# A change to a kernel

A Trainium2 kernel in raw Bass. Each change is traced through the code before it is run; then its result is given, and at the end why.

## The inputs

From the reference program:

~~~python
D_MODEL = 1024
BATCH = 1
SEQ = 256
DEPTH = 1
CTX_LEN = 256
GRID_W = 64
EPS = 1e-6
N_MOD = 9
D_FF = 2816
M_HEADS = 4
M_HD = 128
M_W = M_HEADS * M_HD
CONV_W = 3
CHUNK = 128
POOL_WINDOWS = (2, 4, 8, 16)
POOL_GROUPS = len(POOL_WINDOWS)
POOL_W = 512
POOL_GW = POOL_W // POOL_GROUPS
MIX_W = M_W + POOL_W
M_COLS = 3 * M_W + 4 * M_HEADS
IN_COLS = M_COLS + POOL_W
DEPTH_2 = 2
CHUNK_2 = 64
Q_BLOCK = 128
N_BRANCHES = 3
BRANCH_WIDTH = 512
SB_HEADS = 8
SB_HEAD_DIM = BRANCH_WIDTH // SB_HEADS
CONV_CHANNELS = BRANCH_WIDTH
CONV_WIDTH = 31
GLA_HEADS = 4
GLA_KEY_DIM = BRANCH_WIDTH // 2
GLA_VALUE_DIM = BRANCH_WIDTH
GLA_HEAD_K = GLA_KEY_DIM // GLA_HEADS
GLA_HEAD_V = GLA_VALUE_DIM // GLA_HEADS
GLA_GATE_RANK = 16
GLA_GATE_TAU = 16.0
NORM_EPS = 1e-6
IN_WIDTHS = (
    BRANCH_WIDTH, BRANCH_WIDTH, BRANCH_WIDTH,
    2 * CONV_CHANNELS,
    GLA_KEY_DIM, GLA_KEY_DIM, GLA_VALUE_DIM,
    GLA_VALUE_DIM,
    GLA_GATE_RANK,
    N_BRANCHES * D_MODEL,
)
def setup_inputs(seed=0):
    out = dict(first_inputs(seed))
    for name, value in second_inputs(seed + 1).items():
        if name != "x":
            out[name + "_2"] = value
    return out
def setup_inputs(seed=0):
    import zlib
    import numpy as np
    out = dict(_drawn_inputs(seed))
    spreads = {}
    factors = {'conv_b': 3.141,
     'i_bias': 6.059,
     'head_norm': 2.898,
     'conv_ln_b_2': 5.466,
     'gla_b_alpha_2': 8.0}
    for name, (base, spread) in spreads.items():
        noise = np.random.default_rng([zlib.crc32(name.encode()), seed]).standard_normal(out[name].shape)
        drawn = base * np.exp(spread * noise) if base else spread * noise
        out[name] = __import__('jax').numpy.asarray(drawn.astype(out[name].dtype))
    for name, factor in factors.items():
        out[name] = (out[name] * factor).astype(out[name].dtype)
    return out
~~~

## The kernel

This version passes the check below. Parts that the changes do not touch are left out, as marked.

~~~python
from contextlib import ExitStack
import numpy as np
import concourse.bass as bass
from concourse import mybir
F32 = mybir.dt.float32
F32R = mybir.dt.float32r
ALU = mybir.AluOpType
ACT = mybir.ActivationFunctionType
AX = mybir.AxisListType.X
D, T, FF = 1024, 256, 2816
EPS = 1e-6
NEG = -1e30
# ... lines 13 to 18 stand in the diff
                  ("cw2", 248), ("cb2", 8), ("lng", 8), ("lnb", 8)):
    CV[_name] = _at
    _at += _n
NCOL = _at
RB = {"post1": 0, "post2": 3072, "hn": 9216, "gn": 9728}
NROW = 9728 + 1024
def constants():
# ... lines 26 to 35 left out
    sg = np.zeros((16, 128), np.float32)
# ... lines 37 to 47 left out
    for g, win in enumerate((2, 4, 8, 16)):
        lo, hi = win // 2, win - 1 - win // 2
# ... lines 50 to 61 left out
MODS = (0, 2, 1, 3, 4, 5, 6, 7, 8, 9, 12, 13, 10, 11, 14, 15, 16, 17)
# ... lines 63 to 68 left out
class Tables:
    def __init__(self, I):
        self.I = I
        self.units, self.subs, self.spent = [], [], []
        self.bank, self.uses, self.turn = {}, [0] * 8, 0
# ... lines 74 to 76 left out
        self.slot, self.due, self.before, self.holder = [], [], [], [None] * NSPL
        self.ring, self.guard, self.once = range(4), {}, set()
        self.walk()
    def place(self):
# ... lines 81 to 83 left out
        if s in self.guard:
            kind, key, due, _ = self.guard.pop(s)
# ... lines 86 to 98 left out
    def widen(self, slots, kind, key, at=None, once=False):
        at = len(self.subs) if at is None else at
# ... lines 101 to 109 left out
    def take(self, *key, bank=None):
        b = self.turn % 8 if bank is None else bank
        self.bank[key] = (b, self.uses[b])
        self.uses[b] += 1
        if bank is None:
            self.turn += 1
# ... lines 116 to 124 left out
    def product(self, key, banks, loads):
        for i in range(banks):
            self.take(*key, i)
        self.first[key] = q0 = len(self.subs)
        loads()
        for q in range(q0, len(self.subs) - 1):
            self.inner += 1
            self.spent.append((None, self.inner))
        b, n = self.bank[(*key, banks - 1)]
        self.spent.append((b, n + 1))
# ... lines 135 to 202 left out
    def walk(self):
        I = self.I
# ... lines 205 to 231 left out
        at = len(self.subs)
# ... lines 233 to 256 left out
        for at in range(0, 22, 4):
# ... lines 258 to 320 left out
    def mixer(self, l):
        w = self.I["w_in_2"][l]
        put = lambda name, banks, c, width: self.product((name, l), banks, lambda: self.cols(w, c, width))
        gate = lambda c: put(f"gate{c}", 2, 4112 + 512 * c, 512)
        n = 0
        def steps(count):
            nonlocal n
            for n in range(n, n + count):
                if 2 <= n < 10 and (n - 2) % 4 == 0:
                    self.take("bo", l, (n - 2) // 4)
                if n < 8:
                    self.take("sc", l, n)
            n += 1
# ... lines 334 to 341 left out
        put("sv", 2, 1024, 512)
        put("lr", 1, 4096, 128)
# ... lines 344 to 370 stand in the diff
        self.widen((4, 5, 6, 7, 8), "bank", ("br", l, 1, 1, 1))
        for half in range(2):
            for i in range(2):
                self.take("mg", l, i, half)
        for half in range(2):
            self.product(("wo2", l, half), 2, lambda: self.cols(self.I["w_out_2"][l], half * 512, 512))
        self.widen((18, 19, 20, 21, 22), "bank", ("mg", l, 1, 1), self.first["wo2", l, 0], True)
        self.shape("sh", 3 + 2 * l, 0)
class Memory:
    def __init__(self, nc, stack, I, out):
        self.nc, self.I, self.out = nc, I, out
        self.t = Tables(I)
        sem = lambda n: stack.enter_context(nc.semaphore(n))
        self.raw_in = [sem(f"raw_in{i}") for i in range(NRAW)]
        self.whi_done, self.wlo_done, self.wsub_spent = sem("whi_done"), sem("wlo_done"), sem("wsub_spent")
        self.full = [sem(f"bank_full{i}") for i in range(8)]
        self.free = [sem(f"bank_free{i}") for i in range(8)]
        self.dve, self.act = sem("dve_step"), sem("act_step")
        self.pair_hi, self.xt_done = sem("pair_hi_done"), sem("xt_half_done")
        self.rows_done, self.sil_done, self.sumsq, self.rstd, self.normed, self.x_new = (sem(n) for n in (
            "rows_done", "silu_done", "sumsq_done", "rstd_done", "normed_done", "x_half_new"))
        self.ld_cols, self.ld_ident, self.ld_x, self.ld_ctx, self.ld_sel = (sem(f"ld_{n}") for n in ("cols", "ident", "x", "ctx", "sel"))
        self.ld_gp, self.ld_gate, self.ld_ml, self.ld_mlm, self.ld_pm, self.ld_post, self.ld_mix = (
            sem(f"ld_{n}") for n in ("gp", "gate", "ml", "mlm", "pm", "post", "mix"))
        self.ld_bmod = [sem(f"ld_bmod{i}") for i in range(2)]
        self.c_silu, self.mod_half = sem("c_silu_done"), sem("mod_half_read")
        self.hid_done, self.lf_log, self.st_end, self.st_exp, self.po_dve, self.po_act, self.to_done = (
            sem(n) for n in ("hidden_done", "lf_log_done", "state_end_done", "state_exp_done", "po_dve_done", "po_act_done", "to_done"))
        self.conv1, self.u_done, self.qt_done, self.kv_done, self.e_done, self.qs_done = (
            sem(n) for n in ("conv1_done", "u_done", "qt_done", "kv_done", "e_exp_done", "qs_done"))
        self.pool_mid, self.dt_done, self.mt_done, self.hsq_done, self.hm_done = (
# ... lines 402 to 409 stand in the diff
        self.psum = [stack.enter_context(nc.psum_tensor(f"bank{i}", [128, 512], F32)) for i in range(8)]
        self.low = (nc.sbuf_base + 63) // 32 * 32
        self.high = nc.sbuf_usable_end // 32 * 32 - 32
        self.place()
    def at(self, off, name, shape, dt=F32):
        size = (4 * int(np.prod(shape[1:])) + 31) // 32 * 32
        assert off + size <= self.high, (name, off, size, self.high)
        return self.nc.alloc_sbuf_tensor_at(name, shape, dt, offset=off), off + size
    def place(self):
# ... lines 419 to 427 left out
        self.junk, o = self.at(o, "junk", [128, D])
# ... lines 429 to 432 left out
        self.xTh, o = self.at(xt, "xTh", [128, 8, 256], F32R)
        self.xTl, mid = self.at(o, "xTl", [128, 8, 256], F32R)
# ... lines 435 to 440 stand in the diff
        self.xc, o = self.at(xt + 32768, "xc", [128, 2, D])
        self.gp, o = self.at(o, "gp", [128, 2, D])
# ... lines 443 to 451 left out
        gate = xt + 45056
        self.split_slot(7, gate + 4096)
        self.split_slot(8, gate + 12288)
        self.gate, rest = self.at(gate, "gate", [128, 6, 2, 512])
# ... lines 456 to 550 left out
    def place_mixer(self, o):
        self.stk, o = self.at(o, "stk", [128, 642])
        self.gn, o = self.at(o, "gn", [128, 512])
        self.wa, o = self.at(o, "wa", [17, 256])
        self.lr, o = self.at(o, "lr", [17, 256])
        self.gq, o = self.at(o, "gq", [128, 2, 256])
        self.gk, o = self.at(o, "gk", [128, 2, 256])
        self.gr, o = self.at(o, "gr", [128, 2, 512])
        self.hst2, o = self.at(o, "hst2", [128, 4, 8])
        self.gv, o = self.at(o, "gv", [128, 2, 512])
        self.uC, o = self.at(o, "uC", [128, 4, 286])
        self.sg, q = self.at(o, "sg", [128, 4, 256])
        self.qT, o = self.at(q, "qT", [128, 4, 256])
        self.kT, o = self.at(o, "kT", [128, 4, 256])
# ... lines 565 to 574 stand in the diff
    def __init__(self, m, e):
        for u, sources in enumerate(m.t.units):
            if u - NRAW in m.t.mod_read:
                nb, half, count = m.t.mod_read[u - NRAW]
# ... lines 579 to 581 left out
                else:
                    e.wait_ge(m.mod_half, count)
# ... lines 584 to 597 left out
class Pool:
    def __init__(self, m, e):
        I, t = m.I, m.t
        bias = lambda k: I["b_mod"][0:1, MODS[k] * 512:MODS[k] * 512 + 512].partition_broadcast(2)
# ... lines 602 to 645 left out
class Tensor:
# ... lines 647 to 658 left out
    def bank(self, *key):
        b, n = self.t.bank[key]
        if n:
            self.e.wait_ge(self.m.free[b], n)
        return self.m.psum[b], self.m.full[b]
    def evacuated(self, *key):
        b, n = self.t.bank[key]
        self.e.wait_ge(self.m.free[b], n + 1)
    def mm(self, o, lhsT, rhs, start, stop):
        return self.e.matmul(o, lhsT, rhs, start=start, stop=stop, skip_group_check=True)
# ... lines 669 to 672 left out
    def product(self, keys, xT, n, nsub, kk, width, need, lead=0, tail=0, hooks={}, between={}, each=None, order=None):
        m, e = self.m, self.e
        hi, lo = xT
# ... lines 676 to 711 left out
    def product_w(self, key, xT, ntok, nsub, kk, width, each=None, between={}, need={}):
        m, e = self.m, self.e
        hi, lo = xT
        q0 = self.t.first[key]
        nf, per = width // 128, 512 // ntok
# ... lines 717 to 740 left out
        bank, full = self.bank(*key, half)
# ... lines 742 to 764 left out
    def own(self, s, i):
        if s in (0, 2):
            self.e.wait_ge(self.m.xt_done, self.ready[i] - (s == 0))
# ... lines 768 to 773 left out
        bank, full = self.bank("mod", nb)
# ... lines 775 to 788 left out
        row = m.modr[:, n % 2, :]
# ... lines 790 to 804 left out
        bank, full = self.bank("turn", f, g, 0)
# ... lines 806 to 809 left out
    def spread(self, f):
        m = self.m
        self.e.wait_ge(m.rows_done, f - 1)
        bank, full = self.bank("rows", f)
        for i in range(2):
            ins = self.mm(bank[:, i * 128:i * 128 + 128], m.wide[:, i, :], m.ident[:, :], i == 0, i == 1)
        ins.then_inc(full, 1)
    def ffn(self, f, xT, shape, ahead, lead, tail, spots):
        m, e = self.m, self.e
        hTh, hTl, htok, _, _ = m.ffn[min(f, 2)]
# ... lines 820 to 842 left out
    def hidden(self, f, xT, beside=None, tail=0, hooks={}, between={}):
# ... lines 844 to 858 left out
        cT, xT = (m.cTh, m.cTl), (m.xTh, m.xTl)
# ... lines 860 to 893 left out
        bank, full = self.bank("kt", i)
# ... lines 895 to 935 left out
    def latent(self):
        m, e = self.m, self.e
        xT = (m.xTh, m.xTl)
# ... lines 939 to 964 left out
        bank, full = self.bank("TO", "x")
# ... lines 966 to 968 left out
        bank, full = self.bank("AO")
# ... lines 970 to 1005 left out
        bank, full = self.bank("AV", k)
# ... lines 1007 to 1014 left out
    def heads(self, l, M, count):
        m, e = self.m, self.e
        e.wait_ge(m.hm_done, count)
        for h in range(2):
            bank, full = self.bank("ho", l, h)
            for c in range(2):
                for i in range(2):
                    ins = e.transpose(bank[:, c * 256 + i * 128:c * 256 + i * 128 + 128],
                                      M[:, i, (2 * h + c) * 128:(2 * h + c + 1) * 128], m.ident[:, :])
            ins.then_inc(full, 1)
    def mixer(self, l):
        m, e = self.m, self.e
        xT = (m.xTh, m.xTl)
# ... lines 1028 to 1031 left out
        self.product_w(("sq", l), xT, 256, 4, 2, 512)
        self.product_w(("sk", l), xT, 256, 4, 2, 512)
        self.product([("sv", l)], xT, 2, 4, 2, 512, self.idle)
        self.product_w(("lr", l), xT, 256, 1, 8, 128)
        self.product_w(("gq", l), xT, 256, 2, 4, 256)
        self.product([("gvr", l)], xT, 2, 4, 2, 512, self.idle)
# ... lines 1038 to 1043 stand in the diff
            pr = slice(off, off + 64)
            self.evacuated("sc", l, h)
            if h % 4 == 0:
# ... lines 1047 to 1050 left out
            bank, cs, hc = m.psum[b], (hp % 2) * 256, slice(h * 64, h * 64 + 64)
# ... lines 1052 to 1062 left out
        def scores(h):
            hp, off = h // 2, (h % 2) * 64
            pr = slice(off, off + 64)
# ... lines 1066 to 1071 left out
            self.mm(bank[:, 256:384], m.ident[:, :], m.stk[:, 0:128], False, False).then_inc(full, 1)
        def each():
            n = step[0]
            step[0] += 1
            if 2 <= n < 10:
                values(n - 2)
            if 1 <= n < 9:
# ... lines 1079 to 1135 stand in the diff
                    if g == 0:
                        self.evacuated("bo", l, 0)
                        self.evacuated("bo", l, 1)
                    elif g == 2:
                        self.evacuated("ho", l, 0)
                        self.evacuated("ho", l, 1)
                    else:
                        e.wait_ge(m.bt_done, 4 * (l + 1))
# ... lines 1144 to 1165 left out
class Scalar:
# ... lines 1167 to 1169 left out
        self.new, self.st = [0] * 4, [None] * 4
# ... lines 1171 to 1179 left out
    def own(self):
        self.na += 1
        self.e.wait_ge(self.m.act, self.na)
# ... lines 1183 to 1205 left out
    def stream(self, nsub, lead=0, spot=1, before=None, between={}, each=None):
        if lead:
            ahead = self.used + self.pending
            self.force(ahead + min(lead, spot + 2))
            before()
            self.force(ahead + lead)
            for _ in range(self.pending + lead):
                self.use()
            self.pending = 0
        for u in range(lead, nsub):
            self.force(self.used + 1)
            self.use()
            if u in between:
                between[u]()
            if each:
                each()
    def filled(self, *key):
        b, n = self.t.bank[key]
        self.e.wait_ge(self.m.full[b], n + 1)
        return self.m.psum[b], self.m.free[b]
    def evacuated(self, *key):
        b, n = self.t.bank[key]
        self.e.wait_ge(self.m.free[b], n + 1)
# ... lines 1229 to 1239 left out
    def shift(self, key, half, j, s, xTh, i):
        m, e = self.m, self.e
        sc, sh, k = m.gcol[:, j, s, :], m.modc[:, j, 0, s, :], 4 * half
        bank, free = self.filled(*key, half)
        full = m.fullb[:, self.n.half % 2, :].rearrange("p (c n) -> p c n", c=4)
        if self.n.half >= 2:
            e.wait_ge(m.xt_done, self.n.half - 1)
        for c in range(4):
            ins = e.activation(full[:, c, :], bank[:, c * 128:c * 128 + 128], ACT.Identity,
                               scale=sc[:, k + c:k + c + 1], bias=sh[:, k + c:k + c + 1])
# ... lines 1250 to 1271 left out
        st = self.stat()
# ... lines 1273 to 1276 left out
        e.activation(z, x, ACT.Copy, scale=st[:, 2:3]).then_inc(m.normed, 1)
# ... lines 1278 to 1280 left out
        bank, _ = self.filled("turn", f, g, 0)
        self.hi(hTh[:, 2 * g:2 * g + 2, :].rearrange("p c n -> p (c n)"), bank[:, :])
    def gate(self, f, g, sil, rs=None):
        m, e = self.m, self.e
        for i in range(2):
            bank, _ = self.filled("up", f, g, i)
            e.activation(sil[:, 2 * g + i, :], bank[:, 0:256], ACT.Silu, scale=1.0 if rs is None else rs[:, i:i + 1]).then_inc(m.sil_done, 1)
    def ffn(self, f, scaled, renorm, ahead, lead, tail, spots, pre=5, more=7):
        m, e = self.m, self.e
        hTh, _, _, hx, sil = m.ffn[min(f, 2)]
# ... lines 1291 to 1303 left out
        self.stream(8, lead=lead, spot=spots[0], before=before)
# ... lines 1305 to 1331 left out
    def last(self, nsub, keys, renorm, ahead, tail, pre, more, late=False):
        m, e = self.m, self.e
        st = [self.stat() for _ in range(2)]
# ... lines 1335 to 1364 left out
        bank, free = self.filled("up", f, g, 0)
# ... lines 1366 to 1393 left out
        st = [self.stat() for _ in range(2)]
# ... lines 1395 to 1429 left out
        e.activation(t1, t1, ACT.Exp, scale=-1.0).then_inc(m.act, 1)
        self.own()
        e.activation(t1, t1, ACT.Ln, bias=1.0).then_inc(m.lf_log, 1)
# ... lines 1433 to 1463 left out
    def latent(self):
        m, e = self.m, self.e
        self.stream(8, lead=6, spot=5, before=lambda: self.shape(("sh1", 1), 1, 0, m.xTh))
# ... lines 1467 to 1470 left out
        self.stream(4, between={3: lambda: self.log_gates("x", m.Rx)})
        self.columns("x", m.uPx)
        self.stream(4, between={1: self.latent_conv, 3: self.decays})
# ... lines 1474 to 1476 left out
        for h in range(4):
            bank, _ = self.filled("qk", h)
# ... lines 1479 to 1485 left out
        for k in range(8):
            row = k // 4 * 32 + k % 4
            bank, _ = self.filled("E", k)
# ... lines 1489 to 1501 left out
        for h in range(2):
            bank, _ = self.filled("ho", "ml", h)
            self.hi(m.xTh[:, 2 * h:2 * h + 2, :].rearrange("p c n -> p (c n)"), bank[:, :])
    def decays(self):
        m, e = self.m, self.e
        w, cm = m.Rx[:, 5, :], m.Rx[:, 6, :]
        e.wait_ge(m.st_end, 1)
        e.activation(m.mst[:, 9:12], m.mst[:, 9:12], ACT.Exp).then_inc(m.st_exp, 1)
        e.wait_ge(m.po_dve, 2)
        e.activation(m.PO[:, 3, :], m.PO[:, 3, :], ACT.Exp, scale=-1.0)
        for c in range(2):
            cs = slice(c * 128, c * 128 + 128)
            e.activation(m.PO[:, 1, cs], cm[:, cs], ACT.Exp, scale=-1.0, bias=m.mst[:, 2 + c:3 + c])
            ins = e.activation(m.PO[:, 5, cs], w[:, cs], ACT.Exp, bias=m.mst[:, 7 + c:8 + c])
        ins.then_inc(m.po_act, 1)
# ... lines 1517 to 1521 left out
    def mixer(self, l):
# ... lines 1523 to 1525 left out
        def evac(o, func, *key, scale=1.0, cols=slice(0, 512)):
            bank, free = self.filled(*key)
            e.activation(o, bank[:, cols], func, scale=scale).then_inc(free, 1)
        self.stream(8, lead=8, spot=7, before=before)
# ... lines 1530 to 1537 left out
        for name, o, scale in (("sq", m.qT, 64.0 ** -0.5), ("sk", m.kT, 1.0)):
# ... lines 1539 to 1546 left out
        evac(m.gq[:, :, :].rearrange("p c n -> p (c n)"), ACT.Copy, "gq", l, 0, scale=64.0 ** -0.5)
        self.stream(4)
        for i in range(2):
            e.wait_ge(m.gv_done, 2 * l + i + 1)
            evac(m.gr[:, i, 0:256], ACT.Silu, "gvr", l, i, cols=slice(256, 512))
        self.stream(2)
# ... lines 1553 to 1558 stand in the diff
                bank, _ = self.filled("bo", l, h // 4)
                hp = h // 2
                self.hi(m.bT[0][0][:, hp - 1:hp + 1, :].rearrange("p c n -> p (c n)"), bank[:, :])
        def sticks(h):
            e.wait_ge(m.stick_mm, 8 * l + h + 1)
            b, n = self.t.bank["sc", l, h]
            e.activation(m.ex[:, h % 2, :], m.psum[b][:, 0:384], ACT.Exp).then_inc(m.free[b], 1)
        def scores(h):
            bank, _ = self.filled("sc", l, h)
# ... lines 1568 to 1572 left out
            e.activation(x, bank[:, 0:384], ACT.Abs).then_inc(m.act, 1)
            self.own()
            e.activation(x, x, ACT.Exp, scale=-1.0).then_inc(m.act, 1)
            self.own()
            e.activation(x, x, ACT.Ln, bias=1.0).then_inc(m.ln_done, 1)
        def each():
# ... lines 1579 to 1585 left out
                scores(n)
        self.stream(4, each=each)
# ... lines 1588 to 1633 stand in the diff
            e.wait_ge(m.cvn_done, 4 * l + c + 1)
            e.activation(y[:, c, :], y[:, c, :], ACT.Silu, scale=m.cols[:, a:a + 1], bias=m.cols[:, b:b + 1]).then_inc(m.act, 1)
            self.own()
            self.hi(m.bT[1][0][:, c, :], y[:, c, :])
# ... lines 1638 to 1640 left out
        for half in range(2):
            for i in range(2):
                bank, _ = self.filled("mg", l, i, half)
                self.hi(m.xTh[:, 4 * half:4 * half + 4, i * 128:i * 128 + 128], bank[:, :].rearrange("p (c n) -> p c n", c=4))
        self.last(4, [[("wo2", l, half, i) for i in range(2)] for half in range(2)], False, lambda: self.shape_x(("sh", 3 + 2 * l, 0)), TAIL, 7, 7, late=True)
class Vector:
# ... lines 1647 to 1660 left out
    def step(self):
        self.nv += 1
        return self.nv
    def own(self):
        self.e.wait_ge(self.m.dve, self.step())
# ... lines 1666 to 1680 left out
    def stream(self, nsub, lead=0, spot=1, before=None, between={}, each=None):
        if lead:
            ahead = self.used + self.pending
            self.force(ahead + min(lead, spot + 2))
            before()
            self.force(ahead + lead)
            for _ in range(self.pending + lead):
                self.use()
            self.pending = 0
        for u in range(lead, nsub):
            self.force(self.used + 1)
            self.use()
            if u in between:
                between[u]()
            if each:
                each()
    def filled(self, *key):
        b, n = self.t.bank[key]
        self.e.wait_ge(self.m.full[b], n + 1)
        return self.m.psum[b], self.m.free[b]
    def evacuated(self, *key):
        b, n = self.t.bank[key]
        self.e.wait_ge(self.m.free[b], n + 1)
    def held(self, *key):
        b, _ = self.t.bank[key]
        return self.m.psum[b], self.m.free[b]
# ... lines 1707 to 1712 left out
    def lo(self, dst, src, hi):
        self.n.pair += 1
        self.e.wait_ge(self.m.pair_hi, self.n.pair)
        return self.e.tensor_tensor(dst, src, hi.bitcast(F32), ALU.subtract)
    def rsqrt(self, y, h, u, done):
        m, e = self.m, self.e
        I32 = mybir.dt.int32
        e.tensor_scalar(y.bitcast(I32), h.bitcast(I32), 1, None, ALU.logical_shift_right).then_inc(m.dve, 1)
        self.own()
        e.tensor_scalar(y.bitcast(I32), y.bitcast(I32), -1.0, float(0x5f3759df - 2 ** 22 - 2 ** 31), ALU.mult, ALU.add).then_inc(m.dve, 1)
        for n in range(3):
            self.own()
            if y.shape[-1] == 1:
                e.scalar_tensor_tensor(out=u, in0=y, scalar=h, in1=y, op0=ALU.mult, op1=ALU.mult).then_inc(m.dve, 1)
            else:
                e.tensor_tensor(u, y, y, ALU.mult).then_inc(m.dve, 1)
                self.own()
                e.tensor_tensor(u, u, h, ALU.mult).then_inc(m.dve, 1)
            self.own()
            ins = e.scalar_tensor_tensor(out=y, in0=u, scalar=-1.5, in1=y, op0=ALU.add, op1=ALU.mult)
            ins.then_inc(m.dve if n < 2 or done is None else done, 1)
        if done is None:
            self.own()
    def normalize(self):
        m, e = self.m, self.e
        st = self.stat()
# ... lines 1739 to 1769 left out
        bank, free = self.filled("mod", nb)
# ... lines 1771 to 1799 left out
        bank, free = self.held("turn", f, g, 0)
        o = [h[:, 2 * g:2 * g + 2, :].rearrange("p c n -> p (c n)") for h in (hTh, hTl)]
        self.lo(o[1], bank[:, :], o[0]).then_inc(free, 1)
    def gate(self, f, g, sil, htok):
        m, e = self.m, self.e
        for i in range(2):
            self.n.sil += 1
            e.wait_ge(m.sil_done, self.n.sil)
            bank, free = self.held("up", f, g, i)
            e.tensor_tensor(htok[:, 2 * g + i, :], sil[:, 2 * g + i, :], bank[:, 256:512], ALU.mult).then_inc(free, 1)
# ... lines 1810 to 1820 left out
        self.stream(8, lead=lead, spot=spots[0], before=before)
# ... lines 1822 to 1856 left out
    def spread(self):
        m, e = self.m, self.e
        st, fl = self.stat(), self.stat()
        self.squared()
        self.squared()
        e.tensor_scalar(fl[:, 0:2], st[:, 0:2], EPS, D * EPS * EPS, ALU.mult, ALU.add).then_inc(m.dve, 1)
        self.step()
        e.tensor_scalar(st[:, 2:4], st[:, 0:2], 0.5 / D, 0.5 * EPS, ALU.mult, ALU.add).then_inc(m.dve, 1)
        self.own()
        self.n.rstd += 1
        self.rsqrt(st[:, 4:6], st[:, 2:4], st[:, 6:8], m.rstd)
        e.wait_ge(m.rstd, self.n.rstd)
        for i in range(2):
            ins = e.tensor_scalar(m.wide[:, i, :], m.ident[:, :], 0.0, st[:, 4 + i:5 + i], ALU.mult, ALU.add)
        ins.then_inc(m.rows_done, 1)
        return fl
# ... lines 1873 to 1881 left out
    def last(self, nsub, keys, gp, res, renorm, ahead, tail, pre, more, late=False, loaded=None, floor=None):
        m, e = self.m, self.e
        st = [self.stat() for _ in range(2)]
# ... lines 1885 to 1929 left out
        bank, free = self.filled("up", f, g, 1)
# ... lines 1931 to 1964 left out
        st, floor = [self.stat() for _ in range(2)], [0, 0]
# ... lines 1966 to 2061 left out
        bank, free = self.filled("gin", name, 0)
# ... lines 2063 to 2110 left out
        self.stream(8, lead=6, spot=5, before=lambda: self.shifted(m.xTl, m.xTh, 1))
# ... lines 2112 to 2116 left out
        self.stream(4, between={2: lambda: self.biased("x", m.Rx)})
        self.stream(4, between={0: lambda: self.conv1(m.uPx, m.u), 1: self.latent_gates, 3: self.latent_out})
# ... lines 2119 to 2126 left out
        bank, free = self.filled("TO", "x")
        e.tensor_copy(m.Cx[:, :, :], bank[:, 0:384].rearrange("p (n j) -> p n j", j=64)).then_inc(free, 1)
        self.evacuated("TO", "x")
        bank, free = self.filled("AO")
# ... lines 2131 to 2194 left out
    def attended(self, k):
        m, e = self.m, self.e
        d, h, dn = k // 4, k % 4, m.den[:, k, :]
        bank, free = self.filled("AV", k)
        sums = bank[:, 128:512:256]
# ... lines 2200 to 2207 left out
        for i in range(2):
            hh, src = m.fullb[:, i, h * 128:h * 128 + 128], bank[:, i * 256:i * 256 + 128]
            if d == 0:
                ins = e.tensor_scalar(hh, src, dn[:, 2 + i:3 + i], None, ALU.mult)
            else:
# ... lines 2213 to 2218 stand in the diff
        self.own()
# ... lines 2220 to 2231 stand in the diff
            self.lo(o[1], bank[:, :], o[0]).then_inc(free, 1)
    def mixer(self, l, gain, gp):
        m, e = self.m, self.e
        y = m.junk[:, :].rearrange("p (c n) -> p c n", c=4)
        taps = list(range(31))
        prior = [0] * 4
        def tap():
# ... lines 2239 to 2256 left out
        self.stream(8, lead=8, spot=7, before=lambda: self.gained(("shm", l, 1), 1, gain[1]))
# ... lines 2258 to 2267 left out
        for _ in range(3):
            self.stream(4, each=tap)
        self.stream(1, each=tap)
        bank, free = self.filled("lr", l, 0)
        e.tensor_copy(m.lr[0:16, :], bank[0:16, 0:256]).then_inc(free, 1)
        self.stream(2, each=tap)
        self.stream(4, each=tap)
        for i in range(2):
            bank, _ = self.filled("gvr", l, i)
            e.tensor_copy(m.gv[:, i, 256:512], bank[:, 0:256]).then_inc(m.gv_done, 1)
        self.stream(2, each=tap)
        step = [0]
        def values(h):
            if h % 4 == 3:
# ... lines 2282 to 2284 left out
                self.lo(o[1], bank[:, :], o[0]).then_inc(free, 1)
        def scores(h):
# ... lines 2287 to 2290 left out
            e.scalar_tensor_tensor(out=m.spl[:, h % 2, :], in0=bank[:, 0:384], scalar=0.0, in1=m.ex[:, h % 2, :],
                                   op0=ALU.max, op1=ALU.add).then_inc(m.spl_done, 1)
        def each():
            tap()
            n = step[0]
            step[0] += 1
            if 2 <= n < 10:
# ... lines 2298 to 2310 stand in the diff
        e.scalar_tensor_tensor(out=lav, in0=bank[:, :], scalar=0.0, in1=m.l1[:, :, :].rearrange("p t n -> p (t n)"),
# ... lines 2312 to 2342 stand in the diff
        bank, free = self.filled("mu", l)
# ... lines 2344 to 2365 stand in the diff
                        e.tensor_tensor(m.tm[:, i, :], gg, bank[:, :], ALU.mult).then_inc(m.dve, 1)
                        self.own()
                        e.tensor_tensor(o, o, m.tm[:, i, :], ALU.add).then_inc(free, 1)
        for half in range(2):
            for i in range(2):
                bank, free = self.held("mg", l, i, half)
                d = slice(4 * half, 4 * half + 4), slice(i * 128, i * 128 + 128)
                self.lo(m.xTl[:, d[0], d[1]], bank[:, :].rearrange("p (c n) -> p c n", c=4), m.xTh[:, d[0], d[1]]).then_inc(free, 1)
        self.last(4, [[("wo2", l, half, i) for i in range(2)] for half in range(2)], gp, 1.0, False,
                  lambda: self.gained(("sh", 3 + 2 * l, 0), 0, gain[2]), TAIL, 7, 7, late=True, loaded=16 * (3 * l + 2))
def build(nc, ins, out):
    with ExitStack() as stack:
# ... lines 2378 to 2380 left out
        def _(e):
            Sync(m, e)
        @block.gpsimd
        def _(e):
            Pool(m, e)
        @block.scalar
        def _(e):
            Scalar(m, e)
        @block.vector
        def _(e):
            Vector(m, e)
        @block.tensor
        def _(e):
# ... lines 2394 to 2417 left out
    arrays, ins = {}, {}
    for name, a in layout(inputs).items():
        arrays[f"in_{name}"] = a
        ins[name] = nc.dram_tensor(f"in_{name}", a.shape, mybir.dt.from_np(a.dtype), kind="ExternalInput").ap()
# ... lines 2422 to 2425 left out
~~~

## The check

Each version is built for the chip and then run in the instruction-level simulator with its race detector on. The run must end, and the outputs must be finite and agree with the reference within bounds. A version can fail by a data race, a semaphore race, a deadlock, NaN or inf, wrong values, a read of memory that it has not written, or a refusal by the build. The simulator fills memory that was never written with NaN and refuses most reads of bytes that still belong to an earlier tile. The race detector takes semaphore waits and drains, with what follows from them, as order. Queue order serves between TensorE's matmuls and transposes, except in the row-tile case below; on another engine it does not order a compute instruction's write after an earlier compute instruction's read, whatever the distance. It also counts as data races, when nothing orders them, two engines on one PSUM bank and 32-partition quadrant, reads included; two matmuls from different row tiles of one tiling mode into one bank and quadrant; and two Pool instructions in which different Q7 cores both read or both write the same 16 partitions, the cores being counted from each operand's start partition. A wait on an engine's compute instruction covers its earlier compute instructions. Most reads of SBUF or PSUM bytes last written under another tensor's name are refused, padding included.

## Change 1, to the kernel above

~~~diff
--- before.py
+++ after.py
@@ -13,6 +13,7 @@
 NRAW, NSPL = 4, 23
 TAIL, LEAD = 7, 7
 HALF_H = 22528
+OPENED = (0, 1, 2, 3, 5, 4)
 CV = {}
 _at = 0
 for _name, _n in (("c", 16), ("np1", 24), ("np2", 48), ("cw1", 12), ("cb1", 4), ("ps", 4),
@@ -344,27 +345,27 @@
         put("gq", 1, 2560, 256)
         put("gvr", 2, 3328, 512)
         put("gr", 2, 3840, 256)
+        self.take("la", l)
         put("gk", 2, 2816, 512)
         steps(4)
+        self.take("gt", l)
+        self.take("ch", l)
         gate(1)
         steps(4)
+        for i in range(2):
+            self.take("gs", l, i)
         gate(2)
-        steps(4)
-        self.take("la", l)
-        self.take("gt", l)
-        self.take("ch", l)
-        gate(3)
-        for c in range(4):
-            for p in range(2):
-                self.take("gs", l, c, p)
+        steps(2)
         for i in range(2):
             for x in range(2):
                 self.take("go", l, i, x)
-        gate(4)
+        steps(2)
+        self.take("mu", l)
+        gate(3)
         for h in range(2):
             self.take("ho", l, h)
-        self.take("mu", l)
         self.take("var", l)
+        gate(4)
         for g in (0, 2, 1):
             for half in range(2):
                 self.product(("br", l, g, half), 2, lambda: self.rows(self.I["w_branch_2"][l, g][:, half * 512:half * 512 + 512], 4))
@@ -402,8 +403,8 @@
             sem(n) for n in ("pool_mean_done", "pool_dt_done", "mt_done", "head_square_done", "head_gated"))
         self.sg_done, self.uc_done, self.ln_done, self.spl_done, self.stick_mm, self.value_mm = (
             sem(n) for n in ("sg_done", "uc_done", "score_ln_done", "softplus_done", "stick_mm_done", "value_mm_done"))
-        self.la_ln, self.la_done, self.decay_exp, self.kd_done, self.gv_done, self.gk_done = (
-            sem(n) for n in ("la_ln_done", "la_done", "decay_exp_done", "kd_done", "gv_done", "gk_done"))
+        self.la_ln, self.la_done, self.kd_done, self.gv_done, self.gk_done, self.state_done = (
+            sem(n) for n in ("la_ln_done", "la_done", "kd_done", "gv_done", "gk_done", "chunk_state_done"))
         self.cvs_done, self.cvn_done, self.cva_done, self.bt_done, self.open_done = (
             sem(n) for n in ("conv_squared", "conv_normed", "conv_silu_done", "bt_done", "gate_open"))
         self.stored = sem("stored")
@@ -435,6 +436,8 @@
         self.bT, o = [], mid
         for n in range(3):
             self.split_slot(4 + n, o)
+            if n == 1:
+                self.b1_at = o
             h, o = self.at(o, f"bT{n}h", [128, 4, 256], F32R)
             l, o = self.at(o, f"bT{n}l", [128, 4, 256], F32R)
             self.bT.append((h, l))
@@ -565,10 +568,10 @@
         self.sv, o = self.at(o, "sv", [128, 2, 512])
         self.spl, o = self.at(o, "spl", [128, 2, 384])
         self.ex, o = self.at(o, "ex", [128, 2, 384])
-        self.la, o = self.at(q, "la", [128, 2, 256])
+        self.lam, o = self.at(o, "lam", [128, 8])
+        self.la, o = self.at(self.b1_at, "la", [128, 2, 256])
         self.l1, o = self.at(o, "l1", [128, 2, 256])
         self.Sg, o = self.at(o, "Sg", [128, 2, 4, 128])
-        self.lam, o = self.at(o, "lam", [128, 8])
         self.mg, o = self.at(q, "mg", [128, 2, D])
         self.tm, o = self.at(o, "tm", [128, 2, 512])
 class Sync:
@@ -1038,6 +1041,11 @@
         self.product([("gr", l)], xT, 2, 2, 4, 256, self.idle)
         NL, NO, GT, O5, CH = (m.stk[:, a:b] for a, b in ((128, 256), (256, 384), (384, 512), (512, 640), (640, 642)))
         e.wait_ge(m.ld_mix, 80 * (l + 1))
+        bank, full = self.bank("la", l)
+        self.evacuated("lr", l, 0)
+        for i in range(2):
+            ins = self.mm(bank[:, i * 256:i * 256 + 256], m.lr[:, i * 128:i * 128 + 128], m.wa[:, :], i == 0, i == 1)
+        ins.then_inc(full, 1)
         step = [0]
         def values(h):
             hp, off, r = h // 2, (h % 2) * 64, h % 2
@@ -1079,57 +1087,66 @@
                 sticks(n - 1)
             if n < 8:
                 scores(n)
-        for name in ("gk", "gate1", "gate2"):
-            self.product([(name, l)], xT, 2, 4, 2, 512, self.idle, each=each)
-        bank, full = self.bank("la", l)
-        self.evacuated("lr", l, 0)
-        for i in range(2):
-            ins = self.mm(bank[:, i * 256:i * 256 + 256], m.lr[:, i * 128:i * 128 + 128], m.wa[:, :], i == 0, i == 1)
-        ins.then_inc(full, 1)
-        e.wait_ge(m.la_done, l + 1)
-        bank, full = self.bank("gt", l)
-        for i in range(2):
-            ins = self.mm(bank[:, i * 256:i * 256 + 256], GT, m.la[:, i, :], i == 0, i == 1)
-        ins.then_inc(full, 1)
-        bank, full = self.bank("ch", l)
-        for p in range(2):
+        def decays():
+            e.wait_ge(m.la_done, l + 1)
+            bank, full = self.bank("gt", l)
             for i in range(2):
-                c = p * 4 + 2 * i
-                ins = self.mm(bank[:, c:c + 2], m.la[:, i, p * 128:p * 128 + 128], CH, p == 0 and i == 0, p == 1 and i == 1)
-        ins.then_inc(full, 1)
-        self.product([("gate3", l)], xT, 2, 4, 2, 512, self.idle)
-        e.wait_ge(m.kd_done, l + 1)
-        for c in range(4):
-            i, pr = c // 2, slice((c % 2) * 64, (c % 2) * 64 + 64)
+                ins = self.mm(bank[:, i * 256:i * 256 + 256], GT, m.la[:, i, :], i == 0, i == 1)
+            ins.then_inc(full, 1)
+            bank, full = self.bank("ch", l)
             for p in range(2):
-                bank, full = self.bank("gs", l, c, p)
-                self.mm(bank[:, 0:256], m.gk[pr, i, p * 128:p * 128 + 128], m.gv[pr, i, p * 256:p * 256 + 256], True, True).then_inc(full, 1)
-        self.evacuated("gq", l, 0)
-        for i in range(2):
-            for x in range(2):
-                bank, full = self.bank("go", l, i, x)
-                pr = slice(64 * x, 64 * x + 64)
-                for c in range(2):
+                for i in range(2):
+                    c = p * 4 + 2 * i
+                    ins = self.mm(bank[:, c:c + 2], m.la[:, i, p * 128:p * 128 + 128], CH, p == 0 and i == 0, p == 1 and i == 1)
+            ins.then_inc(full, 1)
+        def chunks():
+            e.wait_ge(m.kd_done, l + 1)
+            for c in range(2):
+                bank, full = self.bank("gs", l, c)
+                pr = slice(c * 64, c * 64 + 64)
+                for i in range(2):
                     for p in range(2):
-                        ch = 2 * i + c
-                        if x == 0:
-                            self.evacuated("gs", l, ch, p)
-                        ins = self.mm(bank[c * 64:c * 64 + 64, p * 128:p * 128 + 128], m.gq[pr, p, ch * 64:ch * 64 + 64],
-                                      m.Sg[pr, p, ch, :], p == 0, p == 1)
+                        for x in range(2):
+                            o, k, v = i * 256 + p * 128, p * 128 + x * 64, p * 256 + x * 128
+                            ins = self.mm(bank[x * 64:x * 64 + 64, o:o + 128], m.gk[pr, i, k:k + 64], m.gv[pr, i, v:v + 128],
+                                          i == 0 and p == 0, i == 1 and p == 1)
                 ins.then_inc(full, 1)
-        self.product([("gate4", l)], xT, 2, 4, 2, 512, self.idle)
-        self.heads(l, m.z[:, 1, :].rearrange("p (t n) -> p t n", t=2), 2 + l)
+        def reads():
+            self.evacuated("gq", l, 0)
+            for i in range(2):
+                for x in range(2):
+                    bank, full = self.bank("go", l, i, x)
+                    pr = slice(64 * x, 64 * x + 64)
+                    for c in range(2):
+                        for p in range(2):
+                            ch = 2 * i + c
+                            if x == 0:
+                                if i:
+                                    self.evacuated("gs", l, c)
+                                else:
+                                    e.wait_ge(m.state_done, 2 * l + c + 1)
+                            ins = self.mm(bank[c * 64:c * 64 + 64, p * 128:p * 128 + 128], m.gq[pr, p, ch * 64:ch * 64 + 64],
+                                          m.Sg[pr, p, ch, :], p == 0, p == 1)
+                    ins.then_inc(full, 1)
+        self.product([("gk", l)], xT, 2, 4, 2, 512, self.idle, each=each)
+        decays()
+        self.product([("gate1", l)], xT, 2, 4, 2, 512, self.idle, each=each)
+        chunks()
+        self.product([("gate2", l)], xT, 2, 4, 2, 512, self.idle, between={2: reads}, each=each)
         y = m.junk[:, :].rearrange("p (c n) -> p c n", c=4)
         e.wait_ge(m.uc_done, 4 * (l + 1))
         bank, full = self.bank("mu", l)
         for c in range(4):
             ins = self.mm(bank[:, 0:256], O5, y[:, c, :], c == 0, c == 3)
         ins.then_inc(full, 1)
+        self.product([("gate3", l)], xT, 2, 4, 2, 512, self.idle)
+        self.heads(l, m.z[:, 1, :].rearrange("p (t n) -> p t n", t=2), 2 + l)
         e.wait_ge(m.cvs_done, l + 1)
         bank, full = self.bank("var", l)
         for c in range(4):
             ins = self.mm(bank[:, 0:256], O5, m.sg[:, c, :], c == 0, c == 3)
         ins.then_inc(full, 1)
+        self.product([("gate4", l)], xT, 2, 4, 2, 512, self.idle)
         def ready(g):
             def need(s, i):
                 if s == 0 and i == 0:
@@ -1553,6 +1570,13 @@
         for i in range(2):
             evac(m.gr[:, i, 256:512], ACT.Silu, "gr", l, i, cols=slice(0, 256))
         e.preload_act_table_set("natural_log_exp_and_others")
+        l1 = m.l1[:, :, :].rearrange("p t n -> p (t n)")
+        bank, _ = self.filled("la", l)
+        e.activation(l1, bank[:, :], ACT.Abs).then_inc(m.act, 1)
+        self.own()
+        e.activation(l1, l1, ACT.Exp, scale=-1.0).then_inc(m.act, 1)
+        self.own()
+        e.activation(l1, l1, ACT.Ln, bias=1.0).then_inc(m.la_ln, 1)
         step = [0]
         def values(h):
             if h % 4 == 3:
@@ -1588,46 +1612,44 @@
         for i in range(2):
             bank, _ = self.filled("gk", l, i)
             e.activation(m.gk[:, i, :], bank[:, 0:256], ACT.Copy).then_inc(m.gk_done, 1)
-        for c in range(1, 3):
-            self.stream(4, each=each)
-            for i in range(2):
-                evac(m.gate[:, c, i, :], ACT.Copy, f"gate{c}", l, i)
-        l1 = m.l1[:, :, :].rearrange("p t n -> p (t n)")
-        bank, _ = self.filled("la", l)
-        e.activation(l1, bank[:, :], ACT.Abs).then_inc(m.act, 1)
-        self.own()
-        e.activation(l1, l1, ACT.Exp, scale=-1.0).then_inc(m.act, 1)
-        self.own()
-        e.activation(l1, l1, ACT.Ln, bias=1.0).then_inc(m.la_ln, 1)
         bank, free = self.filled("ch", l)
         e.activation(m.lam[:, :], bank[:, 0:8], ACT.Exp).then_inc(free, 1)
         e.wait_ge(m.la_done, l + 1)
         evac(l1, ACT.Exp, "gt", l)
+        self.stream(4, each=each)
+        for i in range(2):
+            evac(m.gate[:, 1, i, :], ACT.Copy, "gate1", l, i)
+        H, M = (m.z[:, i, :].rearrange("p (t n) -> p t n", t=2) for i in range(2))
+        def reads():
+            for i in range(2):
+                for x in range(2):
+                    bank, free = self.filled("go", l, i, x)
+                    o = H[:, i, :].rearrange("p (a b n) -> p a b n", a=2, b=2)[:, :, x, :]
+                    e.activation(o, bank[:, 0:256].rearrange("p (a n) -> p a n", a=2), ACT.Copy).then_inc(free, 1)
+            self.evacuated("go", l, 1, 1)
+            e.activation(M, H, ACT.Square).then_inc(m.hsq_done, 1)
+        self.stream(4, between={2: reads}, each=each)
+        for i in range(2):
+            evac(m.gate[:, 2, i, :], ACT.Copy, "gate2", l, i)
+        y = m.junk[:, :].rearrange("p (c n) -> p c n", c=4)
+        self.evacuated("mu", l)
+        e.activation(m.sg[:, :, :], y, ACT.Square).then_inc(m.cvs_done, 1)
         self.stream(4)
         for i in range(2):
             evac(m.gate[:, 3, i, :], ACT.Copy, "gate3", l, i)
-        H, M = (m.z[:, i, :].rearrange("p (t n) -> p t n", t=2) for i in range(2))
-        for i in range(2):
-            for x in range(2):
-                bank, free = self.filled("go", l, i, x)
-                o = H[:, i, :].rearrange("p (a b n) -> p a b n", a=2, b=2)[:, :, x, :]
-                e.activation(o, bank[:, 0:256].rearrange("p (a n) -> p a n", a=2), ACT.Copy).then_inc(free, 1)
-        self.stream(4)
-        for i in range(2):
-            evac(m.gate[:, 4, i, :], ACT.Copy, "gate4", l, i)
-        self.evacuated("go", l, 1, 1)
-        e.activation(M, H, ACT.Square).then_inc(m.hsq_done, 1)
         for h in range(2):
             bank, _ = self.filled("ho", l, h)
             self.hi(m.bT[2][0][:, 2 * h:2 * h + 2, :].rearrange("p c n -> p (c n)"), bank[:, :])
-        for c in range(6):
+        def opened(c):
             if c in (3, 4):
                 self.evacuated(f"gate{c}", l, 1)
             for i in range(2):
                 e.activation(m.gate[:, c, i, :], m.gate[:, c, i, :], ACT.Sigmoid).then_inc(m.open_done, 1)
-        y = m.junk[:, :].rearrange("p (c n) -> p c n", c=4)
-        self.evacuated("mu", l)
-        e.activation(m.sg[:, :, :], y, ACT.Square).then_inc(m.cvs_done, 1)
+        self.stream(4, between={n: lambda n=n: opened(OPENED[n]) for n in range(4)})
+        for i in range(2):
+            evac(m.gate[:, 4, i, :], ACT.Copy, "gate4", l, i)
+        for c in OPENED[4:]:
+            opened(c)
         for c in range(4):
             a = CV["lng"] + 4 * l + c
             b = CV["lnb"] + 4 * l + c
@@ -2213,6 +2235,10 @@
                 ins = e.scalar_tensor_tensor(out=hh, in0=src, scalar=dn[:, 2 + i:3 + i], in1=hh, op0=ALU.mult, op1=ALU.add)
         ins.then_inc(free, 1)
     def heads(self, l, M, H, gate, st, xT, count):
+        self.head_rms(M, st, count)
+        self.head_gate(M, H, gate, st)
+        self.head_split(l, xT)
+    def head_rms(self, M, st, count):
         m, e = self.m, self.e
         e.wait_ge(m.hsq_done, count)
         e.tensor_reduce(st[:, 0, :].rearrange("p (t h) -> p t h", h=4), M.rearrange("p t (h n) -> p t h n", h=4), AX, ALU.add).then_inc(m.dve, 1)
@@ -2220,12 +2246,14 @@
         e.tensor_scalar(st[:, 1, :], st[:, 0, :], 0.5 / 128, 0.5 * EPS, ALU.mult, ALU.add).then_inc(m.dve, 1)
         self.own()
         self.rsqrt(st[:, 2, :], st[:, 1, :], st[:, 3, :], None)
+    def head_gate(self, M, H, gate, st):
         for i in range(2):
             for h in range(4):
                 c = slice(h * 128, h * 128 + 128)
-                ins = e.scalar_tensor_tensor(out=M[:, i, c], in0=H[:, i, c], scalar=st[:, 2, 4 * i + h:4 * i + h + 1], in1=gate[:, i, c],
-                                             op0=ALU.mult, op1=ALU.mult)
-        ins.then_inc(m.hm_done, 1)
+                ins = self.e.scalar_tensor_tensor(out=M[:, i, c], in0=H[:, i, c], scalar=st[:, 2, 4 * i + h:4 * i + h + 1], in1=gate[:, i, c],
+                                                  op0=ALU.mult, op1=ALU.mult)
+        ins.then_inc(self.m.hm_done, 1)
+    def head_split(self, l, xT):
         for h in range(2):
             bank, free = self.held("ho", l, h)
             o = [t[:, 2 * h:2 * h + 2, :].rearrange("p c n -> p (c n)") for t in xT]
@@ -2298,13 +2326,6 @@
                 values(n - 2)
             if n < 8:
                 scores(n)
-        self.stream(4, each=each)
-        for i in range(2):
-            bank, free = self.held("gk", l, i)
-            e.wait_ge(m.gk_done, 2 * l + i + 1)
-            e.tensor_copy(m.gv[:, i, 0:256], bank[:, 256:512]).then_inc(free, 1)
-        for c in range(1, 3):
-            self.stream(4, each=each)
         bank, free = self.held("la", l)
         lav = m.la[:, :, :].rearrange("p t n -> p (t n)")
         e.wait_ge(m.la_ln, l + 1)
@@ -2312,31 +2333,40 @@
                                op0=ALU.min, op1=ALU.subtract).then_inc(free, 1)
         self.evacuated("la", l)
         e.tensor_scalar(lav, lav, 1.0 / 16, None, ALU.mult).then_inc(m.la_done, 1)
-        self.stream(4, each=tap)
+        self.stream(4, each=each)
+        for i in range(2):
+            bank, free = self.held("gk", l, i)
+            e.wait_ge(m.gk_done, 2 * l + i + 1)
+            e.tensor_copy(m.gv[:, i, 0:256], bank[:, 256:512]).then_inc(free, 1)
+        self.evacuated("gr", l, 1)
+        for i in range(2):
+            e.tensor_tensor(m.gr[:, i, :], m.gr[:, i, :], m.gn[:, :], ALU.mult).then_inc(m.dve, 1)
+            self.step()
         self.evacuated("gt", l)
         e.tensor_tensor(m.gk[:, :, :], m.gk[:, :, :], m.l1[:, :, :], ALU.mult).then_inc(m.kd_done, 1)
-        self.evacuated("ch", l)
-        for c in range(4):
+        self.stream(4, each=each)
+        def chunk(c):
+            if c == 0:
+                self.evacuated("ch", l)
+            bank, free = self.filled("gs", l, c % 2)
+            if c == 3:
+                self.evacuated("gs", l, 0)
+            elif c:
+                e.wait_ge(m.state_done, 2 * l + c)
             for p in range(2):
-                bank, free = self.filled("gs", l, c, p)
-                if c:
-                    self.evacuated("gs", l, c - 1, p)
                 for x in range(2):
                     r = slice(64 * x, 64 * x + 64)
-                    o, src = m.Sg[r, p, c, :], bank[r, x * 128:x * 128 + 128]
+                    o, src = m.Sg[r, p, c, :], bank[r, c // 2 * 256 + p * 128:c // 2 * 256 + p * 128 + 128]
                     if c == 0:
                         ins = e.tensor_copy(o, src)
                     else:
                         ins = e.scalar_tensor_tensor(out=o, in0=m.Sg[r, p, c - 1, :], scalar=m.lam[r, p * 4 + c:p * 4 + c + 1], in1=src,
                                                      op0=ALU.mult, op1=ALU.add)
-                ins.then_inc(free, 1)
-        self.stream(4, each=tap)
-        H, M = (m.z[:, i, :].rearrange("p (t n) -> p t n", t=2) for i in range(2))
-        self.evacuated("gr", l, 1)
-        for i in range(2):
-            e.tensor_tensor(m.gr[:, i, :], m.gr[:, i, :], m.gn[:, :], ALU.mult).then_inc(m.dve, 1)
-            self.step()
-        self.heads(l, M, H, m.gr, m.hst2, m.bT[2], 2 + l)
+            ins.then_inc(free if c >= 2 else m.state_done, 1)
+        def chunks(*cs):
+            for c in cs:
+                chunk(c)
+        self.stream(4, between={0: lambda: chunks(0, 1), 1: lambda: chunks(2, 3)}, each=each)
         while taps:
             tap()
         e.wait_ge(m.uc_done, 4 * (l + 1))
@@ -2344,22 +2374,30 @@
         for c in range(4):
             ins = e.tensor_tensor(y[:, c, :], y[:, c, :], bank[:, 0:256], ALU.subtract)
         ins.then_inc(free, 1)
+        H, M = (m.z[:, i, :].rearrange("p (t n) -> p t n", t=2) for i in range(2))
+        self.stream(4, between={0: lambda: self.head_rms(M, m.hst2, 2 + l), 1: lambda: self.head_gate(M, H, m.gr, m.hst2)})
+        self.head_split(l, m.bT[2])
         n4 = m.uC[:, :, 0:256]
-        bank, free = self.filled("var", l)
-        e.tensor_scalar(n4[:, 0, :], bank[:, 0:256], 0.5, 0.5 * EPS, ALU.mult, ALU.add).then_inc(free, 1)
-        self.evacuated("var", l)
-        self.rsqrt(n4[:, 1, :], n4[:, 0, :], n4[:, 2, :], None)
-        for c in range(4):
-            e.tensor_tensor(y[:, c, :], y[:, c, :], n4[:, 1, :], ALU.mult).then_inc(m.cvn_done, 1)
-            self.lo(m.bT[1][1][:, c, :], y[:, c, :], m.bT[1][0][:, c, :]).then_inc(m.bt_done, 1)
+        def spread():
+            bank, free = self.filled("var", l)
+            e.tensor_scalar(n4[:, 0, :], bank[:, 0:256], 0.5, 0.5 * EPS, ALU.mult, ALU.add).then_inc(free, 1)
+            self.evacuated("var", l)
+            self.rsqrt(n4[:, 1, :], n4[:, 0, :], n4[:, 2, :], None)
+        def normed():
+            for c in range(4):
+                e.tensor_tensor(y[:, c, :], y[:, c, :], n4[:, 1, :], ALU.mult).then_inc(m.cvn_done, 1)
+        self.stream(4, between={0: spread, 1: normed})
         for g in (0, 2, 1):
+            if g == 2:
+                for c in range(4):
+                    self.lo(m.bT[1][1][:, c, :], y[:, c, :], m.bT[1][0][:, c, :]).then_inc(m.bt_done, 1)
             for half in range(2):
                 self.stream(2)
                 for i in range(2):
                     c = 2 * g + half
                     o, gg = m.mg[:, i, half * 512:half * 512 + 512], m.gate[:, c, i, :]
                     bank, free = self.filled("br", l, g, half, i)
-                    e.wait_ge(m.open_done, 12 * l + 2 * c + i + 1)
+                    e.wait_ge(m.open_done, 12 * l + 2 * OPENED.index(c) + i + 1)
                     if g == 0:
                         e.tensor_tensor(o, gg, bank[:, :], ALU.mult).then_inc(free, 1)
                     else:
~~~

### Trace

**Step 1, hunks in order.**
- `OPENED` is a new gate order.
- `Tables.mixer`: `la` is taken before `gk`, `gt`/`ch` before `gate1`, two `gs` banks instead of eight before `gate2`, `go` after two steps of `gate2`, `mu` before `gate3`, `ho`/`var` before `gate4`.
- `Memory`: `decay_exp` goes, `state_done` comes, and `b1_at` is recorded. `la`, `l1`, `Sg` move onto bT1, and `lam` goes after `ex`.
- Tensor: the `la` matmul is early. `decays`, `chunks`, `reads` are new, and `mu`, `heads`, `var` are reordered.
- Scalar: `l1`, `go`, Square and the sigmoids move.
- Vector: `heads` is split in three, `chunk` uses `state_done`, and the `lo` calls of bT1 come at g == 2.

**Step 2, space.** `la` is 2048 B, `l1` 2048 B, `Sg` 2·4·128·4 = 4096 B: 8192 B in all. bT1h and bT1l are 4096 B each, so `la` and `l1` fill bT1h and `Sg` fills bT1l exactly. `mg` (8192 B) lies over `qT` and `kT`, and `tm` (4096 B) over `sv`. `lam` adds 32 B after `ex`. The base of that region is in left-out lines, so no total can be formed.

**Step 3, does split slot 5, also at bT1, clash with `la`?** The code from `put("gq"...)` to the end of `Tables.mixer` only adds slots, 4 to 8 by `widen((4, 5, 6, 7, 8), "bank", ("br", l, 1, 1, 1))`, so these slots leave the ring before that; the lines that do so are left out. bT0 in slot 4 is already filled during the score steps. Earlier weights in slot 5 are read by TensorE before `la`, and ScalarE writes `l1` only after `filled("la", l)`.

**Step 4, bank order.** Let `la` be turn k. Then `gk` is k+1, k+2; sc0 k+3, sc1 k+4, bo0 k+5, sc2 k+6, sc3 k+7; `gt` k+8, `ch` k+9; `gate1` k+10, k+11; sc4 k+12, sc5 k+13, bo1 k+14, sc6 k+15, sc7 k+16; `gs` k+17, k+18; `gate2` k+19, k+20; `go` k+21 to k+24; `mu` k+25; `gate3` k+26, k+27; `ho` k+28, k+29; `var` k+30; `gate4` k+31, k+32. TensorE issues uses of each bank in this order.

**Step 5, does a reused bank deadlock?**
- sc5 takes bo0's bank. At n = 5 TensorE runs `values(3)` before `scores(5)`. Vector also runs `values(n - 2)` before `scores(n)`, so its `lo` frees bo0.
- sc7 takes `gt`'s bank, freed by `evac(l1, ACT.Exp, "gt", l)` before ScalarE's `gate1` stream.
- `ch` takes gk0's bank, freed by Vector's copy into `gv` right after the `gk` stream; the `gk_done` it needs precedes ScalarE's wait on `ch`.
- The second `go` takes bo1's bank. `values(7)` is at n = 9, sub 1 of `gate2`, and `reads` is at 2.
- The fourth `go` takes sc7's bank, freed by `sticks(7)` at n = 8.
- `gs` takes `ch`'s bank and gate1's first, both freed by ScalarE without needing `gs`.
No cycle appears.

**Step 6, early decay.** TensorE waits on `ld_mix` and `evacuated("lr", l, 0)` before `la`. ScalarE makes `l1` and raises `la_ln`; Vector waits for it, writes `la` and raises `la_done`. ScalarE's second write of `l1` waits for `la_done`, so Vector's read is over. The product `gk * l1` waits for `gt` evacuated. Its `kd_done` also covers the earlier `gv` copies.

**Step 7, `gs` flags and tiles.** For c = 0 the operands start at partition 0, for c = 1 at 64, and each c has its own bank, so no two row tiles share one. `start` holds at i = 0, p = 0 for x = 0 (quadrants 0, 1) and x = 1 (quadrants 2, 3). The Trainium skill's PSUM page says the first matmul clears bits for the whole bank in the quadrants it writes, and later disjoint columns then overwrite. The columns 0, 128, 256, 384 are disjoint and come once per x. All four outputs are right.

**Step 8, state chain.** Chunk 0 reads bank 0 column p·128, chunk 3 reads bank 1 column 256 + p·128; this matches i = c // 2. Partition 64x holds keys p·128 + 64x and values p·256 + 128x, the old head pairing. For l = 0: chunks 0 and 1 raise `state_done` to 1 and 2; chunk 1 waits for 1, chunk 2 for 2, chunk 3 for bank 0's free. For l = 1 they wait for 3 and 4. TensorE waits 2l+1, 2l+2, then the two frees before chunks 2 and 3. The x = 1 matmuls follow those waits. Each `gs` bank is freed once, after its second reader. `lam` is covered by `evacuated("ch", l)`.

**Step 9, bT1 overwritten.** ScalarE's `hi` writes over `la` and `l1`: its waits on `go` follow the `gt`/`ch` matmuls and `kd_done`. Vector's `lo` writes over `Sg`: its wait on `mu` follows all `go` matmuls. TensorE reads bT1 only after `bt_done`.

**Step 10, sigmoid reads of gate2.** The old `evacuated("go", l, 1, 1)` followed the gate2 copy; it now precedes it. Is `opened(2)` unordered? gate0 and gate1 stay covered by the `go` wait. For gate2, ScalarE waits `filled` on `gate3`, whose matmuls need weight parts that ScalarE split after the gate2 copy. That wait therefore covers it. gate3 and gate4 have their own waits; gate5's copy is unseen, but it is not among those moved.

**Step 11, `open_done`.** Vector waits 12l + 2·index(c) + i + 1. c = 5 needs 9, 10; c = 4 needs 11, 12; c = 2, 3 need 5 to 8. ScalarE opens 0, 1, 2, 3, 5, 4, which agrees.

**Step 12, normalisation.** TensorE's `mu` waits `uc_done`, and Vector drains `taps` before `filled("mu")`. ScalarE's Square waits for `mu` freed, `var` waits `cvs_done`, and `spread` waits for `var`; so y is scaled after Square has read it. The own waits in `head_rms` cover the subtraction. `uC` is reused only after `uc_done`.

**Step 13, pair counts and heads.** ScalarE's `hi` order is ho0, ho1, bT1 c = 0..3, `mg`. Vector's `lo` order is the same. Vector raises `hm_done` during gate3, and TensorE waits for it after gate3. At g == 2 the `lo` calls need only Silu results, whose `cvn_done` came during gate4. The g = 1 matmuls wait for `bt_done`, raised before Vector's g = 2 stream, so nothing circles.

**Step 14, H and M in `z`.** They are written during gate2 now. The body of `tap` and the Pool loads are left out; printed lines show no other mixer user of `z`. `decay_exp` has no printed user.

**Step 15, weighing.** No printed line gives a fault. The riskiest new access is `l1`, `la` and `Sg` on bT1's bytes; `filled("la", l)` closes the entry and the `go` and `mu` waits close the exit. What remains is unseen: slot 5's exit from the ring, 32 B of space, and users of `z`. The forecast is a pass.

Verdict before the run: it passes the check (chance of passing: 77 in 100).

### Result

The version passed the check. It also gave the right result on a Trainium2 chip.

## Why change 1 passed

A near version failed with a data race:

~~~text
PsumBankConflict: PSUM bank conflict (core 0): PE WRITE(bank1) and the earlier PE WRITE(bank1) both use PSUM bank 1, partitions 0-31, and nothing orders them: the earlier instruction is PE instruction #6966 and engine PE is only synchronized with PE instructions through #6942. PSUM collision: two Tensor Engine matmuls from different row tiles (stationary operands at SBUF partitions 0 and 64, tiling mode 64x64) write the same PSUM bank quadrant (partitions 0-63 and 0-63) without ordering. The PE array runs different row tiles of one tiling mode concurrently; on trn2 this is NRT error 1004 (PSUM_COLLISION) at 4 or more fp32 columns per matmul and silently wrong sums at 1-2 columns.
[cut]
~~~

From that version to this one (the hunks that bear on the fault; one other is left out):

~~~diff
--- before.py
+++ after.py
@@ -1102,13 +1102,13 @@
         def chunks():
             e.wait_ge(m.kd_done, l + 1)
-            for i in range(2):
-                bank, full = self.bank("gs", l, i)
-                for c in range(2):
-                    pr = slice(c * 64, c * 64 + 64)
+            for c in range(2):
+                bank, full = self.bank("gs", l, c)
+                pr = slice(c * 64, c * 64 + 64)
+                for i in range(2):
                     for p in range(2):
                         for x in range(2):
-                            o, k, v = c * 256 + p * 128, p * 128 + x * 64, p * 256 + x * 128
+                            o, k, v = i * 256 + p * 128, p * 128 + x * 64, p * 256 + x * 128
                             ins = self.mm(bank[x * 64:x * 64 + 64, o:o + 128], m.gk[pr, i, k:k + 64], m.gv[pr, i, v:v + 128],
-                                          c == 0 and p == 0, c == 1 and p == 1)
+                                          i == 0 and p == 0, i == 1 and p == 1)
                 ins.then_inc(full, 1)
         def reads():
@@ -1122,5 +1122,8 @@
                             ch = 2 * i + c
                             if x == 0:
-                                self.evacuated("gs", l, i)
+                                if i:
+                                    self.evacuated("gs", l, c)
+                                else:
+                                    e.wait_ge(m.state_done, 2 * l + c + 1)
                             ins = self.mm(bank[c * 64:c * 64 + 64, p * 128:p * 128 + 128], m.gq[pr, p, ch * 64:ch * 64 + 64],
                                           m.Sg[pr, p, ch, :], p == 0, p == 1)
@@ -2346,13 +2349,13 @@
             if c == 0:
                 self.evacuated("ch", l)
-            bank, free = self.filled("gs", l, c // 2)
-            if c == 2:
+            bank, free = self.filled("gs", l, c % 2)
+            if c == 3:
                 self.evacuated("gs", l, 0)
             elif c:
-                self.own()
+                e.wait_ge(m.state_done, 2 * l + c)
             for p in range(2):
                 for x in range(2):
                     r = slice(64 * x, 64 * x + 64)
-                    o, src = m.Sg[r, p, c, :], bank[r, c % 2 * 256 + p * 128:c % 2 * 256 + p * 128 + 128]
+                    o, src = m.Sg[r, p, c, :], bank[r, c // 2 * 256 + p * 128:c // 2 * 256 + p * 128 + 128]
                     if c == 0:
                         ins = e.tensor_copy(o, src)
@@ -2360,9 +2363,5 @@
                         ins = e.scalar_tensor_tensor(out=o, in0=m.Sg[r, p, c - 1, :], scalar=m.lam[r, p * 4 + c:p * 4 + c + 1], in1=src,
                                                      op0=ALU.mult, op1=ALU.add)
-            if c % 2:
-                ins.then_inc(free, 1)
-            else:
-                ins.then_inc(m.dve, 1)
-                self.step()
+            ins.then_inc(free if c >= 2 else m.state_done, 1)
         def chunks(*cs):
             for c in cs:
~~~

The weakest place is the chunk-state product in TensorE's `chunks`. Its operands start at partition 0 for c = 0 and at 64 for c = 1, which makes two row tiles. `bank, full = self.bank("gs", l, c)` stands outside the i loop, so all eight matmuls of one row tile go to one bank and the other tile gets the other bank.

The near version had `bank, full = self.bank("gs", l, i)` with the c loop inside. There `m.gk[pr, i, k:k + 64]` started at 0 and then at 64 while the output stayed in one bank. The message names stationary operands at partitions 0 and 64, tiling mode 64x64, and partitions 0-63 of bank 1. That matches two x = 0 matmuls with different c, the likely pair.

The deciding rule is in the message and in the Trainium skill's PSUM page: different row tiles may not write one bank at the same time, and queue order does not separate them.

The regrouping obliges the readers to change too. Chunk c reads bank `c % 2` at column `c // 2 * 256 + p * 128`. `state_done` publishes chunks 0 and 1, and the two frees publish chunks 2 and 3.

The trace in hindsight. The forecast was right. Step 7 decided it: it gave each row tile its own bank, which is what the near version lacked, and checked the start flags on both partition halves. Step 8 closed the matching columns and counts. Step 10 rested on unseen splitting code for gate2. The bank turns close it without that: gate2 holds k+19 and k+20, gate3's second bank is k+27 and `ho` 0 is k+28, and ScalarE waits for both to be filled before `opened`. The pass settles step 3's ring exit of slot 5, step 2's 32 bytes and step 14's unseen users of `z`, as far as the check goes. The chip run gave the right result.

To carry over. When small matmuls are packed into fewer PSUM banks, list each one's stationary start partition against its output bank and quadrants. Two row tiles of one tiling mode may share a bank quadrant only with a wait or an explicit drain between them, and regrouping the banks means recounting the readers' columns and semaphores.
